# A change to a kernel

A Trainium2 kernel in raw Bass. Each change is traced through the code before it is run; then its result is given, and at the end why.

## The inputs

From the reference program:

~~~python
D_MODEL = 1024
BATCH = 1
SEQ = 256
DEPTH = 1
HEAD_DIM = 64
N_HEADS = D_MODEL // HEAD_DIM
N_HEADS_MOBA = N_HEADS // 2
N_HEADS_DIL = N_HEADS - N_HEADS_MOBA
MOBA_BLOCK = 256
MOBA_TOPK = 3
Q_BLOCK = 128
DILATED_BRANCHES = ((128, 1), (512, 4), (2048, 16))
D_FF = ((8 * D_MODEL // 3 + 255) // 256) * 256
ROPE_THETA = 10000.0
RMS_EPS = 1e-6
NEG_INF = -1e30
ATTN_SCALE = 1.0 / math.sqrt(HEAD_DIM)
kernel_name = "hybrid_moba_dilated_parallel_heads"
_drawn_inputs = setup_inputs
def setup_inputs(seed: int = 0) -> dict:
    key = jax.random.key(seed)
    ks = jax.random.split(key, 12)
    f32 = jnp.float32
    x = jax.random.normal(ks[0], (BATCH, SEQ, D_MODEL), f32)
    attn_norm = 1.0 + 0.02 * jax.random.normal(ks[1], (D_MODEL,), f32)
    w_in = jax.random.normal(ks[2], (D_MODEL, 3 * D_MODEL), f32) * D_MODEL ** -0.5
    moba_out_norm = 1.0 + 0.02 * jax.random.normal(ks[3], (N_HEADS_MOBA * HEAD_DIM,), f32)
    dil_out_norm = 1.0 + 0.02 * jax.random.normal(ks[4], (N_HEADS_DIL * HEAD_DIM,), f32)
    w_out = jax.random.normal(ks[5], (D_MODEL, D_MODEL), f32) * D_MODEL ** -0.5
    ffn_norm = 1.0 + 0.02 * jax.random.normal(ks[6], (D_MODEL,), f32)
    w_gate = jax.random.normal(ks[7], (D_MODEL, D_FF), f32) * D_MODEL ** -0.5
    w_up = jax.random.normal(ks[8], (D_MODEL, D_FF), f32) * D_MODEL ** -0.5
    w_down = jax.random.normal(ks[9], (D_FF, D_MODEL), f32) * D_FF ** -0.5
    final_norm = 1.0 + 0.02 * jax.random.normal(ks[10], (D_MODEL,), f32)
    return {"x": x, "attn_norm": attn_norm, "w_in": w_in,
            "moba_out_norm": moba_out_norm, "dil_out_norm": dil_out_norm,
            "w_out": w_out, "ffn_norm": ffn_norm, "w_gate": w_gate,
            "w_up": w_up, "w_down": w_down, "final_norm": final_norm}
def setup_inputs(seed=0):
    import zlib
    import numpy as np
    out = dict(_drawn_inputs(seed))
    spreads = {}
    factors = {'moba_out_norm': 5.565, 'dil_out_norm': 5.325, 'ffn_norm': 4.907, 'final_norm': 2.935}
    for name, (base, spread) in spreads.items():
        noise = np.random.default_rng([zlib.crc32(name.encode()), seed]).standard_normal(out[name].shape)
        drawn = base * np.exp(spread * noise) if base else spread * noise
        out[name] = __import__('jax').numpy.asarray(drawn.astype(out[name].dtype))
    for name, factor in factors.items():
        out[name] = (out[name] * factor).astype(out[name].dtype)
    return out
~~~

## The kernel

This version passes the check below. Parts that the changes do not touch are left out, as marked.

~~~python
import concourse.bass as bass
from concourse import mybir
from contextlib import ExitStack
SEQ, D_MODEL, HEAD_DIM, D_FF = 256, 1024, 64, 2816
EPS = 1e-6
P = 128
SH = SEQ // P
KT = D_MODEL // P
NB = 512
GW = D_MODEL // 2
GH = GW // HEAD_DIM
HPAIRS = GH // 2
RING = 12
QUAD = 4
NQ = RING // QUAD
FC = 256
NCH = D_FF // FC
FT = FC // P
QKV_BLOCKS = 6 * KT
OUT_BLOCKS = KT * D_MODEL // NB
GU_BLOCKS = KT
DOWN_BLOCKS = FT * D_MODEL // NB
# ... lines 23 to 30 stand in the diff
C_END = C_MASK + 2 * MASK_W
# ... lines 32 to 72 stand in the diff
BANK6 = {item: n for n, item in enumerate(TURNS)}
def attention_tile(u_tile):
    u, r = u_tile // 2, u_tile % 2
# ... lines 76 to 83 stand in the diff
    with ctx:
        def sb(name, shape, dt=f32):
            return ctx.enter_context(nc.sbuf_tensor(name, shape, dt))
        def sem(name):
            return ctx.enter_context(nc.semaphore(name))
        raw = sb("raw", [P, RING, NB])
        w_hi = sb("w_hi", [P, RING, NB], f32r)
# ... lines 91 to 98 stand in the diff
        x_lo = sb("x_lo", [P, KT, SEQ], f32r)
        o_hi = sb("o_hi", [P, KT, SEQ], f32r)
        o_lo = sb("o_lo", [P, KT, SEQ], f32r)
        qk = sb("qk", [P, 2, SH, GW])
        rot = sb("rot", [P, 2, SH, GW])
        rope_a = sb("rope_a", [P, GW])
        rope_b = sb("rope_b", [P, GW])
        vals = sb("vals", [P, 2, SH, GW])
        qkT = sb("qkT", [P, 2, 2, HPAIRS, SEQ])
        probs = sb("probs", [P, 4, NB])
        probsT = sb("probsT", [P, 2, NB])
        o_sb = sb("o_sb", [P, 2, SH, GW])
        neg_max = sb("neg_max", [P, 2, SH, GH])
        sums = sb("sums", [P, 2, SH, GH])
        rsums = sb("rsums", [P, 2, SH, GH])
        junk = sb("junk", [P, D_MODEL], bf16)
        silu = sb("silu", [P, SH, FC])
        hid = sb("hid", [P, SH, FC])
        h_hi = sb("h_hi", [P, FT * SH, P], f32r)
        h_lo = sb("h_lo", [P, FT * SH, P], f32r)
        ssq = sb("ssq", [P, 10])
        ssq2 = sb("ssq2", [P, 10])
        msq = sb("msq", [P, 10])
        rstd = sb("rstd", [P, 10])
        neg_half = sb("neg_half", [P, 10])
        bank = [ctx.enter_context(nc.psum_tensor(f"bank{i}", [P, NB], f32)) for i in range(8)]
# ... lines 125 to 130 stand in the diff
        in_gout = sem("in_gout")
# ... lines 132 to 139 stand in the diff
        xt_lo = sem("xt_lo")
        taken = sem("taken")
        rope_mul = sem("rope_mul")
        rotated = sem("rotated")
        b6_full = sem("b6_full")
# ... lines 145 to 152 left out
        ot_lo = sem("ot_lo")
# ... lines 154 to 156 left out
        rstd_ready = sem("rstd_ready")
        res_done = sem("res_done")
# ... lines 159 to 162 left out
        ht_lo = sem("ht_lo")
        fin_ready = sem("fin_ready")
        out_sent = sem("out_sent")
        RSTD_ORDER = ["attn", "o00", "o01", "o10", "o11", "ffn", "final"]
        rstd_count = {n: i + 1 for i, n in enumerate(RSTD_ORDER)}
# ... lines 168 to 216 stand in the diff
                    sp.dma_start(out[0, s * P:(s + 1) * P, n * NB:(n + 1) * NB],
                                 xs[:, s, n * NB:(n + 1) * NB]).then_inc(out_sent, 16)
            sp.wait_ge(out_sent, 16 * 2 * SH)
        @block.tensor
        def _(pe):
            def three_pass(dst, a_hi, a_lo, slot, first, last):
                w1, w2 = w_hi[:, slot, :], w_lo[:, slot, :]
# ... lines 224 to 231 stand in the diff
                        kt = 2 * j + a
# ... lines 233 to 249 stand in the diff
                    for p in range(HPAIRS):
                        ins = pe.transpose(bank[6][:, p * P:(p + 1) * P], rot[:, qk_i, s, p * P:(p + 1) * P], ident)
                    ins.then_inc(b6_full, 1)
                elif kind == "score":
                    _, g, u = it
                    pe.wait_ge(b6_free, BANK6[("turn", g, 1, 1)] + 1)
# ... lines 256 to 259 left out
                    for i in range(NB // keys):
                        for r in range(2):
                            head = attention_tile(2 * u + r)[1][i]
                            rows = slice(64 * r, 64 * r + 64)
                            ins = pe.matmul(bank[4 + r][:, i * keys:(i + 1) * keys],
                                            qkT[rows, g, 0, head // 2, half * P:(half + 1) * P],
                                            qkT[rows, g, 1, head // 2, 0:keys], start=True, stop=True)
                    ins.then_inc(scored, 1)
                elif kind == "probs":
                    _, g, t = it
                    T = g * SC_TILES + t
                    pe.wait_ge(exp_done, T + 1)
# ... lines 272 to 274 left out
                    ins.then_inc(b6_full, 1)
                elif kind == "values":
# ... lines 277 to 279 left out
                    pe.wait_ge(b6_free, BANK6[("probs", g, t)] + 1)
                    if t == 0:
                        pe.wait_ge(taken, 2 * (3 * g + 2) + 2)
# ... lines 283 to 285 left out
                    for i, head in enumerate(heads):
                        for b in range(kb):
                            at = (i * kb + b) * P
                            ins = pe.matmul(bank[7][:, head * HEAD_DIM:(head + 1) * HEAD_DIM],
                                            probsT[:, T % 2, at:at + P],
                                            vals[:, g, b, head * HEAD_DIM:(head + 1) * HEAD_DIM],
                                            start=(b == 0), stop=(b == kb - 1))
                    ins.then_inc(valued, 1)
                elif kind == "oturn":
# ... lines 295 to 297 left out
                    for k in range(KT // 2):
                        ins = pe.transpose(bank[6][:, k * P:(k + 1) * P], o_sb[:, g, s, k * P:(k + 1) * P], ident)
                    ins.then_inc(b6_full, 1)
                elif kind == "ffnturn":
                    n = it[1]
# ... lines 303 to 346 stand in the diff
                ins.then_inc(blk_done, 1)
# ... lines 348 to 354 stand in the diff
                    for s in range(SH):
# ... lines 356 to 362 stand in the diff
                        pe.wait_ge(ht_lo, c + 1)
# ... lines 364 to 370 stand in the diff
                pe.wait_ge(hid_ready, c * 2)
                for k in range(KT):
# ... lines 373 to 405 stand in the diff
                if squared[0]:
# ... lines 407 to 420 stand in the diff
                    j = it[1]
                    g, w = j // 3, j % 3
                    act.wait_ge(blk_done, j * KT + KT)
                    act.wait_ge(rstd_ready, rstd_count["attn"])
                    for s in range(SH):
                        if w < 2:
                            if g:
                                act.wait_ge(rotated, w * 2 + s + 1)
                            dst = qk[:, w, s, :]
                        else:
                            dst = vals[:, g, s, :]
                        act.activation(dst, bank[2 * (j % 2) + s][:], ACT.Copy,
                                       scale=rstd[:, s:s + 1]).then_inc(taken, 1)
                elif kind == "turn":
                    _, g, qk_i, s = it
                    act.wait_ge(b6_full, BANK6[it] + 1)
                    act.activation(qkT[:, g, qk_i, :, s * P:(s + 1) * P],
                                   bank[6][:].rearrange("p (h s) -> p h s", h=HPAIRS), ACT.Copy,
                                   scale=1.0 if qk_i else HEAD_DIM ** -0.5).then_inc(b6_free, 1)
                elif kind == "score":
                    _, g, u = it
                    for t in (2 * u, 2 * u + 1):
                        half, heads, keys = attention_tile(t)
                        T = g * SC_TILES + t
                        act.wait_ge(max_ready, T + 1)
                        for i, head in enumerate(heads):
                            piece = probs[:, T % 4, i * keys:(i + 1) * keys]
                            ins = act.activation(piece, piece, ACT.Exp, bias=neg_max[:, g, half, head:head + 1],
                                                 scale=-1.0, accum_out=sums[:, g, half, head:head + 1])
                        ins.then_inc(exp_done, 1)
                elif kind == "probs" and it[2] % 2 == 0:
                    T = it[1] * SC_TILES + it[2]
                    act.wait_ge(b6_full, BANK6[it] + 1)
                    if T >= 2:
                        act.wait_ge(valued, T - 1)
                    act.activation(probsT[:, T % 2, :], bank[6][:], ACT.Copy).then_inc(b6_free, 1)
                elif kind == "oturn":
                    _, g, s = it
                    n = g * 2 + s
                    sum_squares(o_sb[:, g, s, :], GW, ssq[:, 2 + n:3 + n])
# ... lines 461 to 476 stand in the diff
                    item(it)
            def gated(c, done, first):
                act.wait_ge(blk_done, done)
                if first:
                    act.wait_ge(rstd_ready, rstd_count["ffn"])
                for s in range(SH):
                    if not first:
                        act.wait_ge(hid_ready, c * 2 + (s - 1))
                    act.activation(silu[:, s, :], bank[4 + s][:, 0:FC], ACT.Silu,
                                   scale=rstd[:, 6 + s:7 + s]).then_inc(silu_done, 1)
# ... lines 487 to 515 stand in the diff
            def split_lo(slot, ready):
                dve.wait_ge(hi_ready, ready)
                dve.tensor_tensor(w_lo[:, slot:slot + 2, :], raw[:, slot:slot + 2, :],
                                  w_hi[:, slot:slot + 2, :].bitcast(f32), ALU.subtract).then_inc(lo_ready, 1)
# ... lines 520 to 558 stand in the diff
                swapped = qk[:, w, s, :].rearrange("p (h a d) -> p h a d", h=GH, a=2)[:, :, ::-1, :]
                cos = tab[:, C_COS + s * HEAD_DIM:C_COS + (s + 1) * HEAD_DIM]
                sin = tab[:, C_SIN + s * HEAD_DIM:C_SIN + (s + 1) * HEAD_DIM]
                dve.wait_ge(taken, 2 * (3 * g + w) + s + 1)
                if n:
                    dve.wait_ge(rotated, n)
                dve.tensor_tensor(rope_a[:].rearrange("p (h d) -> p h d", h=GH), src,
                                  cos.unsqueeze(1).to_broadcast([P, GH, HEAD_DIM]), ALU.mult).then_inc(rope_mul, 1)
                dve.tensor_tensor(rope_b[:].rearrange("p (h a d) -> p h a d", h=GH, a=2), swapped,
                                  sin.rearrange("p (a d) -> p a d", a=2).unsqueeze(1)
                                  .to_broadcast([P, GH, 2, HEAD_DIM // 2]), ALU.mult).then_inc(rope_mul, 1)
                dve.wait_ge(rope_mul, 2 * n + 2)
                if g:
                    dve.wait_ge(b6_full, BANK6[("turn", 0, w, s)] + 1)
                dve.tensor_tensor(rot[:, w, s, :], rope_a[:], rope_b[:], ALU.add).then_inc(rotated, 1)
            def item(it):
                kind = it[0]
                if kind == "take" and it[1] % 3 < 2:
                    if it[1] == 0:
                        dve.wait_ge(in_tab, 16)
                    for s in range(SH):
                        rotate(it[1] // 3, it[1] % 3, s)
                elif kind == "score":
                    _, g, u = it
                    dve.wait_ge(scored, g * 3 + u + 1)
                    for t in (2 * u, 2 * u + 1):
# ... lines 585 to 596 left out
                        ins.then_inc(max_ready, 1)
                elif kind == "probs" and it[2] % 2:
                    T = it[1] * SC_TILES + it[2]
                    dve.wait_ge(b6_full, BANK6[it] + 1)
                    if T >= 2:
                        dve.wait_ge(valued, T - 1)
                    dve.tensor_copy(probsT[:, T % 2, :], bank[6][:]).then_inc(b6_free, 1)
                elif kind == "values" and it[2] in (1, SC_TILES - 1):
# ... lines 605 to 611 left out
                    dve.tensor_tensor(o_sb[:, g, half, :].rearrange("p (h d) -> p h d", h=GH),
                                      bank[7][:].rearrange("p (h d) -> p h d", h=GH),
                                      rsums[:, g, half, :].unsqueeze(2).to_broadcast([P, GH, HEAD_DIM]),
                                      ALU.mult).then_inc(o_ready, 1)
                elif kind == "oturn":
                    _, g, s = it
# ... lines 618 to 624 stand in the diff
                                      ALU.mult).then_inc(b6_free, 1)
                    dve.wait_ge(ot_hi, n + 1)
                    dve.tensor_tensor(o_lo[:, g * 4:g * 4 + 4, s * P:(s + 1) * P],
                                      scaled[:, n % 2, :].rearrange("p (k s) -> p k s", k=4),
                                      o_hi[:, g * 4:g * 4 + 4, s * P:(s + 1) * P].bitcast(f32),
                                      ALU.subtract).then_inc(ot_lo, 1)
                elif kind == "residual":
                    g, n = it[1] // 2, it[1] % 2
                    dve.wait_ge(blk_done, QKV_BLOCKS + 8 * g + 4 * n + 4)
                    for s in range(SH):
                        dve.wait_ge(rstd_ready, rstd_count[f"o{g}{s}"])
                        if g:
                            dve.wait_ge(res_done, 2 * n + s + 1)
                        cols = xs[:, s, n * NB:(n + 1) * NB]
# ... lines 639 to 650 stand in the diff
                for s in range(SH):
                    dve.wait_ge(silu_done, c * 2 + (s + 1))
                    dve.scalar_tensor_tensor(hid[:, s, :], bank[4 + s][:, FC:2 * FC], rstd[:, 6 + s:7 + s],
                                             silu[:, s, :], ALU.mult, ALU.mult).then_inc(hid_ready, 1)
            def hidden_lo(c):
                dve.wait_ge(ht_hi, c + 1)
# ... lines 657 to 690 stand in the diff
                                             ALU.mult, ALU.mult).then_inc(fin_ready, 1)
        @block.gpsimd
        def _(pool):
            pool.memset(neg_half[:], -0.5).then_inc(consts_ready, 1)
            pool.wait_ge(consts_ready, 1)
            made = [0]
            def link(ins):
                made[0] += 1
                ins.then_inc(msq_step, 1)
                pool.wait_ge(msq_step, made[0])
            def inverse_rms(cols, width, squares, parts):
                pool.wait_ge(sq_done, squares)
                c = slice(*cols)
                src = ssq[:, c]
                if parts == 2:
                    link(pool.tensor_tensor(ssq[:, c], ssq[:, c], ssq2[:, c], ALU.add))
                link(pool.tensor_scalar(msq[:, c], src, 1.0 / width, EPS, ALU.mult, ALU.add))
                pool.tensor_tensor(rstd[:, c], msq[:, c], neg_half[:, c], ALU.pow).then_inc(rstd_ready, 1)
            inverse_rms((0, 2), D_MODEL, 2, 1)
# ... lines 710 to 716 stand in the diff
    from concourse.bass_utils import run_bass_kernel_spmd
    table = np.zeros((P, C_END), np.float32)
    table[:, C_ID:C_ID + P] = np.eye(P)
    inv_freq = np.float32(10000.0) ** (-np.arange(0, HEAD_DIM, 2, dtype=np.float32) / np.float32(HEAD_DIM))
    ang = np.arange(SEQ, dtype=np.float32)[:, None] * inv_freq[None, :].astype(np.float32)
    half = HEAD_DIM // 2
    for s in range(SH):
        a = ang[s * P:(s + 1) * P]
        c0, s0 = C_COS + s * HEAD_DIM, C_SIN + s * HEAD_DIM
        table[:, c0:c0 + half] = table[:, c0 + half:c0 + HEAD_DIM] = np.cos(a)
        table[:, s0 + half:s0 + HEAD_DIM] = np.sin(a)
        table[:, s0:s0 + half] = -np.sin(a)
    t, k = np.arange(SEQ)[:, None], np.arange(SEQ)[None, :]
    rel = t - k
    seen = [(rel >= 0).astype(int), sum(((rel >= 0) & (rel <= w) & (rel % d == 0)).astype(int)
                                        for w, d in ((128, 1), (512, 4), (2048, 16)))]
    for g in range(2):
        m = np.where(seen[g] > 0, np.log(np.maximum(seen[g], 1)), -1e30).astype(np.float32)
        m0 = C_MASK + g * MASK_W
# ... lines 736 to 746 stand in the diff
    r = run_bass_kernel_spmd(nc, [arrays], core_ids=[0])
    return r.results[0]["out_0"]
~~~

## The check

Each version is built for the chip and then run in the instruction-level simulator with its race detector on. The run must end, and the outputs must be finite and agree with the reference within bounds. A version can fail by a data race, a semaphore race, a deadlock, NaN or inf, wrong values, a read of memory that it has not written, or a refusal by the build. The simulator fills memory that was never written with NaN and refuses most reads of bytes that still belong to an earlier tile.

## Change 1, to the kernel above

~~~diff
--- before.py
+++ after.py
@@ -23,8 +23,10 @@
 STEP_BLOCKS = GU_BLOCKS + DOWN_BLOCKS
 FFN0 = QKV_BLOCKS + OUT_BLOCKS
 STEP1 = FFN0 + GU_BLOCKS
+LAG = 4
 BLOCKS = FFN0 + NCH * STEP_BLOCKS
 PAIRS = BLOCKS // 2
+P0 = (STEP1 + RING - LAG) // 2
 SC_TILES = 6
 C_ID, C_COS, C_SIN, C_MASK = 0, P, P + SH * HEAD_DIM, P + 2 * SH * HEAD_DIM
 MASK_W = P + SEQ
@@ -32,41 +34,42 @@
 G_ATTN, G_MIX, G_FFN, G_END = 0, KT, 2 * KT, 3 * KT
 PLAN = {
     7: [("take", 0)],
-    11: [("turn", 0, 0, 0)],
-    12: [("turn", 0, 0, 1)],
+    12: [("turn", 0, 0, 0)],
+    14: [("turn", 0, 0, 1)],
     15: [("take", 1)],
-    19: [("turn", 0, 1, 0)],
-    20: [("turn", 0, 1, 1), ("score", 0, 0)],
-    22: [("score", 0, 1)],
-    23: [("take", 2), ("probs", 0, 0)],
-    24: [("probs", 0, 1), ("values", 0, 0)],
-    25: [("values", 0, 1), ("score", 0, 2)],
-    26: [("probs", 0, 2)],
-    27: [("probs", 0, 3), ("values", 0, 2)],
-    28: [("values", 0, 3)],
-    29: [("probs", 0, 4)],
-    30: [("probs", 0, 5), ("values", 0, 4)],
-    31: [("values", 0, 5), ("take", 3)],
-    33: [("oturn", 0, 0)],
-    35: [("turn", 1, 0, 0)],
-    36: [("turn", 1, 0, 1)],
-    38: [("oturn", 0, 1)],
-    39: [("take", 4)],
-    43: [("turn", 1, 1, 0)],
-    44: [("turn", 1, 1, 1), ("score", 1, 0)],
-    46: [("score", 1, 1)],
-    47: [("take", 5), ("probs", 1, 0)],
-    48: [("probs", 1, 1), ("values", 1, 0)],
-    49: [("values", 1, 1), ("score", 1, 2)],
-    50: [("probs", 1, 2)],
+    20: [("turn", 0, 1, 0)],
+    21: [("turn", 0, 1, 1)],
+    22: [("score", 0, 0)],
+    23: [("take", 2)],
+    24: [("score", 0, 1)],
+    25: [("probs", 0, 0)],
+    26: [("probs", 0, 1), ("values", 0, 0)],
+    27: [("values", 0, 1), ("score", 0, 2)],
+    28: [("probs", 0, 2)],
+    29: [("probs", 0, 3), ("values", 0, 2)],
+    30: [("values", 0, 3)],
+    31: [("probs", 0, 4), ("take", 3)],
+    32: [("probs", 0, 5), ("values", 0, 4)],
+    33: [("values", 0, 5)],
+    34: [("oturn", 0, 0)],
+    36: [("turn", 1, 0, 0)],
+    37: [("turn", 1, 0, 1)],
+    39: [("take", 4), ("oturn", 0, 1)],
+    44: [("turn", 1, 1, 0)],
+    45: [("turn", 1, 1, 1), ("score", 1, 0)],
+    47: [("score", 1, 1), ("take", 5)],
+    48: [("probs", 1, 0)],
+    49: [("probs", 1, 1), ("values", 1, 0)],
+    50: [("values", 1, 1), ("score", 1, 2), ("probs", 1, 2)],
     51: [("probs", 1, 3), ("values", 1, 2), ("residual", 0)],
-    52: [("values", 1, 3), ("probs", 1, 4), ("oturn", 1, 0)],
-    53: [("probs", 1, 5), ("values", 1, 4)],
-    54: [("values", 1, 5)],
-    55: [("residual", 1), ("oturn", 1, 1)],
+    52: [("values", 1, 3), ("oturn", 1, 0)],
+    53: [("probs", 1, 4)],
+    54: [("probs", 1, 5), ("values", 1, 4)],
+    55: [("values", 1, 5), ("residual", 1), ("oturn", 1, 1)],
     59: [("residual", 2)],
-    62: [("ffnturn", 0), ("ffnturn", 1)],
-    63: [("residual", 3), ("ffnturn", 2), ("ffnturn", 3)],
+    61: [("ffnturn", 0)],
+    62: [("ffnturn", 1)],
+    63: [("residual", 3)],
 }
 STEPS = [(i, item) for i in range(FFN0) for item in PLAN.get(i, [])]
 TURNS = [item for _, item in STEPS if item[0] in ("turn", "probs", "oturn")]
@@ -76,8 +79,7 @@
     if u == 0:
         return 0, [2 * i + r for i in range(4)], P
     return 1, [4 * (u - 1) + 2 * i + r for i in range(2)], SEQ
-def build(nc, x, w_in, w_out, w_gate, w_up, w_down, attn_norm, moba_norm, dil_norm, ffn_norm,
-          final_norm, table, out):
+def build(nc, x, x_turned, weights, gains, final_norm, table, out):
     f32, f32r, bf16 = mybir.dt.float32, mybir.dt.float32r, mybir.dt.bfloat16
     ALU, ACT = mybir.AluOpType, mybir.ActivationFunctionType
     ctx = ExitStack()
@@ -91,8 +93,8 @@
         w_lo = sb("w_lo", [P, RING, NB], f32r)
         xs = sb("xs", [P, SH, D_MODEL])
         tab = sb("tab", [P, C_END])
-        gain_rows = sb("gain_rows", [G_END, P])
         gain = sb("gain", [P, G_END])
+        xT = sb("xT", [P, KT, SEQ])
         gain_out = sb("gain_out", [P, D_MODEL])
         scaled = sb("scaled", [P, 2, NB])
         x_hi = sb("x_hi", [P, KT, SEQ], f32r)
@@ -125,6 +127,8 @@
         ident = tab[:, C_ID:C_ID + P]
         raw_full = [sem(f"raw_full{i}") for i in range(NQ)]
         in_x = [sem(f"in_x{s}") for s in range(SH)]
+        in_xT = [sem(f"in_xT{j}") for j in range(KT // 2)]
+        raw_first = sem("raw_first")
         in_gain = sem("in_gain")
         in_ident = sem("in_ident")
         in_tab = sem("in_tab")
@@ -132,8 +136,6 @@
         hi_ready = sem("hi_ready")
         lo_ready = sem("lo_ready")
         blk_done = sem("blk_done")
-        gain_pe = sem("gain_pe")
-        gain_ready = sem("gain_ready")
         xt_pe = sem("xt_pe")
         xt_gained = sem("xt_gained")
         xt_hi = sem("xt_hi")
@@ -168,49 +170,29 @@
         block = ctx.enter_context(nc.Block())
         @block.sync
         def _(sp):
-            sp.dma_start(xs[:, 0, :], x[0, 0:P, :]).then_inc(in_x[0], 16)
-            def quad(q, count, pieces):
-                if not isinstance(q, int) or q >= NQ:
-                    sp.wait_ge(lo_ready, count * 2 - 4)
-                pos = pieces[0]
-                for slot, cols, src in pieces[1]:
-                    sp.dma_start(raw[:, slot[0]:slot[1], cols[0]:cols[1]], src).then_inc(raw_full[pos], 16)
-            def rows(w, k0, k1, c0, width):
-                return w[k0 * P:k1 * P, c0:c0 + width].rearrange("(k p) n -> p k n", p=P)
-            for q in range(FFN0 // QUAD):
-                s0 = q % NQ * QUAD
-                if q < QKV_BLOCKS // QUAD:
-                    j, k0 = q // 2, q % 2 * QUAD
-                    w, c0 = w_in, (j % 3) * D_MODEL + (j // 3) * GW
-                else:
-                    t = q - QKV_BLOCKS // QUAD
-                    w, k0, c0 = w_out, t // 2 * QUAD, t % 2 * NB
-                quad(q, q, (q % NQ, [((s0 + 2 * h, s0 + 2 * h + 2), (0, NB),
-                                      rows(w, k0 + 2 * h, k0 + 2 * h + 2, c0, NB)) for h in range(2)]))
-                if q == 2:
-                    sp.dma_start(tab[:, P:C_END], table[:, P:C_END]).then_inc(in_tab, 16)
-                if q == 12:
-                    sp.dma_start(gain_out[:], final_norm.partition_broadcast(P)).then_inc(in_gout, 16)
-            def gate_up(c, q, count, pos):
-                for h in range(2):
-                    quad(q, count + h, (pos + h, [
-                        (((pos + h) * QUAD, (pos + h + 1) * QUAD), (g * FC, g * FC + FC),
-                         w[h * QUAD * P:(h + 1) * QUAD * P, bass.ds(c * FC, FC)]
-                         .rearrange("(k p) n -> p k n", p=P))
-                        for g, w in enumerate((w_gate, w_up))]))
-            def down(c, q, count, pos):
-                if not isinstance(q, int) or q >= NQ:
-                    sp.wait_ge(lo_ready, count * 2 - 4)
-                for t in range(FT):
-                    sp.dma_start(
-                        raw[:, pos * QUAD + 2 * t:pos * QUAD + 2 * t + 2, :].rearrange("p a n -> p (a n)"),
-                        w_down[bass.ds(c * FC + t * P, P), :]).then_inc(raw_full[pos], 16)
-            gate_up(0, FFN0 // QUAD, FFN0 // QUAD, 1)
-            with sp.Fori(1, NCH) as c:
-                gate_up(c, c, c * NQ + (STEP1 // QUAD - NQ), 0)
-                down(c - 1, c, c * NQ + (STEP1 // QUAD - NQ + 2), 2)
-            last = (BLOCKS - DOWN_BLOCKS) // QUAD
-            down(NCH - 1, last, last, 0)
+            def load_xT(j):
+                sp.dma_start(xT[:, 2 * j:2 * j + 2, :], x_turned[:, 2 * j:2 * j + 2, :]).then_inc(in_xT[j], 16)
+            def quad(q, pos):
+                sp.dma_start(raw[:, pos * QUAD:(pos + 1) * QUAD, :].rearrange("p b n -> p (b n)"),
+                             weights[bass.ds(q, 1), :, :].rearrange("q p n -> (q p) n")).then_inc(raw_full[pos], 16)
+            load_xT(0)
+            sp.dma_start(raw[:, 0:2, :].rearrange("p b n -> p (b n)"), weights[0, :, 0:2 * NB]).then_inc(raw_first, 16)
+            load_xT(1)
+            sp.dma_start(raw[:, 2:4, :].rearrange("p b n -> p (b n)"),
+                         weights[0, :, 2 * NB:4 * NB]).then_inc(raw_full[0], 16)
+            load_xT(2)
+            quad(1, 1)
+            load_xT(3)
+            quad(2, 2)
+            for s in range(SH):
+                sp.dma_start(xs[:, s, :], x[0, s * P:(s + 1) * P, :]).then_inc(in_x[s], 16)
+            with sp.Fori(1, BLOCKS // RING) as r:
+                for pos in range(NQ):
+                    sp.wait_ge(lo_ready, r * (RING // 2) + (2 * pos + 2 - RING // 2))
+                    quad(r * NQ + pos, pos)
+            for q in range(BLOCKS // RING * NQ, BLOCKS // QUAD):
+                sp.wait_ge(lo_ready, 2 * q - 4)
+                quad(q, q % NQ)
             for s in range(SH):
                 for n in range(2):
                     sp.wait_ge(fin_ready, 2 * s + n + 1)
@@ -224,8 +206,7 @@
                 pe.matmul(dst, a_hi, w1, start=first, stop=False)
                 pe.matmul(dst, a_hi, w2, start=False, stop=False)
                 return pe.matmul(dst, a_lo, w1, start=False, stop=last)
-            def x_turn(n):
-                j = n % 4
+            def x_turn(j):
                 dst = bank[4 + j]
                 for a in range(2):
                     for s in range(SH):
@@ -233,17 +214,12 @@
                         ins = pe.transpose(dst[:, a * SEQ + s * P:a * SEQ + (s + 1) * P],
                                            xs[:, s, kt * P:(kt + 1) * P], ident)
                 ins.then_inc(xt_pe, 1)
-            pe.wait_ge(in_ident, 16)
-            pe.wait_ge(in_gain, 16 * 4)
-            pe.transpose(bank[0][:, 0:G_END], gain_rows[:], tab[0:G_END, C_ID:C_ID + G_END]).then_inc(gain_pe, 1)
-            for s in range(SH):
-                pe.wait_ge(in_x[s], 16)
-            for n in range(4):
-                x_turn(n)
             def item(it):
                 kind = it[0]
                 if kind == "turn":
                     _, g, qk_i, s = it
+                    if it == TURNS[0]:
+                        pe.wait_ge(in_ident, 16)
                     pe.wait_ge(rotated, g * 4 + qk_i * 2 + s + 1)
                     if BANK6[it]:
                         pe.wait_ge(b6_free, BANK6[it])
@@ -303,44 +279,57 @@
                     pe.wait_ge(res_done, 6 + 2 * (n // 2))
                     if n == 2:
                         pe.wait_ge(b6_free, len(TURNS))
-                    x_turn(4 + n)
-            def proj_block(i):
-                if i % 2 == 0:
+                    x_turn(n)
+            def qkv_block(i):
+                j, k = i // KT, i % KT
+                if k % 2 == 0:
                     pe.wait_ge(lo_ready, i // 2 + 1)
-                if i < QKV_BLOCKS:
-                    j, k = i // KT, i % KT
-                    if j == 0 and k % 2 == 0:
-                        pe.wait_ge(xt_lo, k // 2 + 1)
-                    if j == 0 and k == 0:
-                        pe.wait_ge(gain_ready, 1)
-                    if j >= 2 and k == 0:
-                        pe.wait_ge(taken, 2 * (j - 2) + 2)
-                    a_hi, a_lo, b0, first, last = x_hi, x_lo, 2 * (j % 2), k == 0, k == KT - 1
-                else:
-                    t = i - QKV_BLOCKS
-                    g, n, kk = t // 8, t // 4 % 2, t % 4
-                    k = g * 4 + kk
-                    if t % 8 == 0:
-                        pe.wait_ge(ot_lo, 2 * g + 2)
-                    if kk == 0:
-                        if g == 0:
-                            pe.wait_ge(taken, 10 + 2 * n)
-                        else:
-                            pe.wait_ge(res_done, 2 * n + 2)
-                    a_hi, a_lo, b0, first, last = o_hi, o_lo, 2 * n, kk == 0, kk == 3
+                if j == 0:
+                    pe.wait_ge(xt_lo, k + 1)
+                if j >= 2 and k == 0:
+                    pe.wait_ge(taken, 2 * (j - 2) + 2)
                 for s in range(SH):
                     cols = slice(s * P, (s + 1) * P)
-                    ins = three_pass(bank[b0 + s][:], a_hi[:, k, cols], a_lo[:, k, cols], i % RING, first, last)
+                    ins = three_pass(bank[2 * (j % 2) + s][:], x_hi[:, k, cols], x_lo[:, k, cols], i % RING,
+                                     k == 0, k == KT - 1)
                 ins.then_inc(blk_done, 1)
-            for i in range(FFN0):
-                proj_block(i)
+            def out_block(i, s):
+                t = i - QKV_BLOCKS
+                g, n, kk = t // 8, t // 4 % 2, t % 4
+                if s == 0 and kk % 2 == 0:
+                    pe.wait_ge(lo_ready, i // 2 + 1)
+                if n == 0 and kk == 0:
+                    pe.wait_ge(ot_lo, 2 * g + s + 1)
+                if kk == 0:
+                    if g == 0:
+                        pe.wait_ge(taken, 8 + 2 * n + s + 1)
+                    else:
+                        pe.wait_ge(res_done, 2 * n + s + 1)
+                k, cols = g * 4 + kk, slice(s * P, (s + 1) * P)
+                ins = three_pass(bank[2 * n + s][:], o_hi[:, k, cols], o_lo[:, k, cols], i % RING, kk == 0, kk == 3)
+                if s == SH - 1:
+                    ins.then_inc(blk_done, 1)
+            for i in range(QKV_BLOCKS):
+                qkv_block(i)
                 for it in PLAN.get(i, []):
                     item(it)
+            for i in range(QKV_BLOCKS, QKV_BLOCKS + OUT_BLOCKS // 2):
+                for s in range(SH):
+                    out_block(i, s)
+                for it in PLAN.get(i, []):
+                    item(it)
+            for i in range(QKV_BLOCKS + OUT_BLOCKS // 2, FFN0, QUAD):
+                for s in range(SH):
+                    for b in range(QUAD):
+                        out_block(i + b, s)
+                        if s == SH - 1:
+                            for it in PLAN.get(i + b, []):
+                                item(it)
             def gate_up(pair0, k, slot, first_chunk):
                 if k % 2 == 0:
                     pe.wait_ge(lo_ready, pair0 + (k // 2 + 1))
                     if first_chunk:
-                        pe.wait_ge(xt_lo, 4 + k // 2 + 1)
+                        pe.wait_ge(xt_lo, KT + k // 2 + 1)
                 for s in range(SH):
                     cols = slice(s * P, (s + 1) * P)
                     ins = three_pass(bank[4 + s][:], x_hi[:, k, cols], x_lo[:, k, cols], slot, k == 0, k == KT - 1)
@@ -348,7 +337,7 @@
             def turn_hidden(c, c_is_zero):
                 pe.wait_ge(hid_ready, c * 2 + 2)
                 if c_is_zero:
-                    pe.wait_ge(xt_gained, 8)
+                    pe.wait_ge(xt_gained, 4)
                 else:
                     pe.wait_ge(ht_lo, c)
                 for t in range(FT):
@@ -356,7 +345,7 @@
                         ins = pe.transpose(bank[6][:, (t * SH + s) * P:(t * SH + s + 1) * P],
                                            hid[:, s, t * P:(t + 1) * P], ident)
                 ins.then_inc(ht_pe, 1)
-            def down(c, pair0, slot0, first, last):
+            def down(c, pair0, slot0, first):
                 for t in range(FT):
                     pe.wait_ge(lo_ready, pair0 + (t + 1))
                     if t == 0:
@@ -364,7 +353,7 @@
                     for n in range(2):
                         for s in range(SH):
                             ins = three_pass(bank[2 * n + s][:], h_hi[:, t * SH + s, :], h_lo[:, t * SH + s, :],
-                                             slot0 + 2 * t + n, first and t == 0, last and t == FT - 1)
+                                             slot0 + 2 * t + n, first and t == 0, False)
                         ins.then_inc(blk_done, 1)
             def step(c, first=False):
                 pair0 = c * (STEP_BLOCKS // 2) + (STEP1 - STEP_BLOCKS) // 2
@@ -373,33 +362,46 @@
                     gate_up(pair0, k, k, False)
                     if k == 1:
                         turn_hidden(c - 1, first)
-                down(c - 1, pair0 + GU_BLOCKS // 2, GU_BLOCKS, first, False)
+                down(c - 1, pair0 + GU_BLOCKS // 2, GU_BLOCKS, first)
+            pe.wait_ge(xt_gained, 2)
             for k in range(KT):
                 gate_up(FFN0 // 2, k, (FFN0 + k) % RING, True)
+                if k == 1:
+                    item(("ffnturn", 2))
+                    item(("ffnturn", 3))
             pe.wait_ge(res_done, 8)
             step(1, first=True)
             with pe.Fori(2, NCH) as c:
                 step(c)
             turn_hidden(NCH - 1, False)
-            down(NCH - 1, (BLOCKS - DOWN_BLOCKS) // 2, 0, False, True)
+            pe.wait_ge(lo_ready, PAIRS)
+            pe.wait_ge(ht_lo, NCH)
+            for s in range(SH):
+                for n in range(2):
+                    for t in range(FT):
+                        ins = three_pass(bank[2 * n + s][:], h_hi[:, t * SH + s, :], h_lo[:, t * SH + s, :],
+                                         2 * t + n, False, t == FT - 1)
+                    ins.then_inc(blk_done, 1)
         @block.scalar
         def _(act):
+            act.dma_start(gain[:], gains[:, :]).then_inc(in_gain, 16)
             act.dma_start(tab[:, 0:P], table[:, 0:P]).then_inc(in_ident, 16)
-            for g0, vec in ((G_ATTN, attn_norm), (G_MIX, moba_norm), (G_MIX + 4, dil_norm), (G_FFN, ffn_norm)):
-                n = vec.shape[0] // P
-                act.dma_start(gain_rows[g0:g0 + n, :], vec.rearrange("(k p) -> k p", p=P)).then_inc(in_gain, 16)
-            act.dma_start(xs[:, 1, :], x[0, P:SEQ, :]).then_inc(in_x[1], 16)
+            act.dma_start(tab[:, P:C_END], table[:, P:C_END]).then_inc(in_tab, 16)
             def split_hi(slot, pos, quad_round, done):
-                act.wait_ge(raw_full[pos], quad_round)
+                if quad_round is not None:
+                    act.wait_ge(raw_full[pos], quad_round)
                 if done is not None:
                     act.wait_ge(blk_done, done)
                 act.activation(w_hi[:, slot:slot + 2, :], raw[:, slot:slot + 2, :], ACT.Copy).then_inc(hi_ready, 1)
             def split_pair(p):
                 q = p // 2
-                split_hi(2 * p % RING, q % NQ, 32 * (q // NQ + 1), 2 * p - 10 if p >= RING // 2 else None)
+                if p == 0:
+                    act.wait_ge(raw_first, 16)
+                split_hi(2 * p % RING, q % NQ, 16 * (q // NQ + 1) if p else None,
+                         2 * p - 10 if p >= RING // 2 else None)
             def xt_upper(n):
                 act.wait_ge(xt_gained, n + 1)
-                act.activation(x_hi[:, 2 * (n % 4):2 * (n % 4) + 2, :].rearrange("p k s -> p (k s)"),
+                act.activation(x_hi[:, 2 * n:2 * n + 2, :].rearrange("p k s -> p (k s)"),
                                scaled[:, n % 2, :], ACT.Copy).then_inc(xt_hi, 1)
             squared = [0]
             def sum_squares(src, width, dst):
@@ -407,14 +409,20 @@
                     act.wait_ge(sq_done, squared[0])
                 squared[0] += 1
                 act.activation(junk[:, 0:width], src, ACT.Square, accum_out=dst).then_inc(sq_done, 1)
-            split_pair(0)
-            for n in range(4):
-                xt_upper(n)
-                split_pair(n + 1)
+            act.wait_ge(in_gain, 16)
+            for n in range(KT // 2):
+                act.wait_ge(in_xT[n], 16)
+                for k in (2 * n, 2 * n + 1):
+                    act.activation(x_hi[:, k, :], xT[:, k, :], ACT.Copy,
+                                   scale=gain[:, G_ATTN + k:G_ATTN + k + 1]).then_inc(xt_hi, 1)
+                split_pair(n)
             for s in range(SH):
                 act.wait_ge(in_x[s], 16)
                 sum_squares(xs[:, s, :], D_MODEL, ssq[:, s:s + 1])
-            split_pair(5)
+            def residual_squares(n):
+                for s in range(SH):
+                    act.wait_ge(res_done, 4 + 2 * n + s + 1)
+                    sum_squares(xs[:, s, n * NB:(n + 1) * NB], NB, (ssq2 if n else ssq)[:, 6 + s:7 + s])
             def item(it):
                 kind = it[0]
                 if kind == "take":
@@ -461,16 +469,13 @@
                     act.wait_ge(b6_free, BANK6[it] + 1)
                     act.activation(o_hi[:, g * 4:g * 4 + 4, s * P:(s + 1) * P],
                                    scaled[:, n % 2, :].rearrange("p (k s) -> p k s", k=4), ACT.Copy).then_inc(ot_hi, 1)
-                elif kind == "residual" and it[1] >= 2:
-                    n = it[1] - 2
-                    for s in range(SH):
-                        act.wait_ge(res_done, 4 + 2 * n + s + 1)
-                        sum_squares(xs[:, s, n * NB:(n + 1) * NB], NB, (ssq2 if n else ssq)[:, 6 + s:7 + s])
+                elif kind == "residual" and it[1] == 2:
+                    residual_squares(0)
                 elif kind == "ffnturn":
-                    xt_upper(4 + it[1])
+                    xt_upper(it[1])
             for i in range(FFN0):
                 if i % 2:
-                    split_pair((i + 11) // 2)
+                    split_pair((i - 1 + RING - LAG) // 2)
                 for it in PLAN.get(i, []):
                     if it[0] == "oturn":
                         act.wait_ge(o_ready, it[1] * 2 + it[2] + 1)
@@ -487,29 +492,34 @@
             def hidden_hi(c):
                 act.wait_ge(ht_pe, c + 1)
                 act.activation(h_hi[:].rearrange("p a s -> p (a s)"), bank[6][:], ACT.Copy).then_inc(ht_hi, 1)
+            split_pair(36)
+            split_pair(37)
+            item(("ffnturn", 2))
+            item(("ffnturn", 3))
+            residual_squares(1)
             split_pair(38)
             split_pair(39)
-            split_pair(40)
+            act.dma_start(gain_out[:], final_norm.partition_broadcast(P)).then_inc(in_gout, 16)
             gated(0, STEP1, True)
-            split_pair(41)
             def step(c, pairs):
                 def split(m):
                     if m < pairs:
-                        split_hi(2 * m, m // 2, c * 32 + 32 * (STEP1 // RING + 1), c * STEP_BLOCKS + (FFN0 - 4 + 2 * m + 2))
+                        q = (P0 + m) // 2
+                        split_hi(2 * (P0 + m) % RING, q % NQ, c * 16 + 16 * (q // NQ),
+                                 c * STEP_BLOCKS + (2 * (P0 + m) - 10 - STEP_BLOCKS))
                 split(0)
                 hidden_hi(c - 1)
-                split(1)
-                split(2)
+                for m in range(1, 5):
+                    split(m)
                 gated(c, c * STEP_BLOCKS + (STEP1 - STEP_BLOCKS + GU_BLOCKS), False)
-                for m in range(3, 6):
-                    split(m)
+                split(5)
             with act.Fori(1, NCH - 1) as c:
                 step(c, 6)
-            step(NCH - 1, 2)
+            step(NCH - 1, 4)
             hidden_hi(NCH - 1)
-            for n in range(2):
-                for s in range(SH):
-                    act.wait_ge(res_done, 8 + 2 * n + s + 1)
+            for s in range(SH):
+                for n in range(2):
+                    act.wait_ge(res_done, 8 + 2 * s + n + 1)
                     sum_squares(xs[:, s, n * NB:(n + 1) * NB], NB, (ssq2 if n else ssq)[:, 8 + s:9 + s])
         @block.vector
         def _(dve):
@@ -520,39 +530,28 @@
             def split_pair(p):
                 split_lo(2 * p % RING, p + 1)
             def xt_scale(n):
-                col = (G_FFN if n >= 4 else G_ATTN) + 2 * (n % 4)
+                col = G_FFN + 2 * n
                 dve.wait_ge(xt_pe, n + 1)
-                if n in (4, 5):
-                    dve.wait_ge(ot_lo, n - 1)
-                elif n >= 2:
-                    dve.wait_ge(xt_lo, n - 1)
+                if n < 2:
+                    dve.wait_ge(ot_lo, n + 3)
+                else:
+                    dve.wait_ge(xt_lo, KT + n - 1)
                 dve.tensor_tensor(scaled[:, n % 2, :].rearrange("p (k s) -> p k s", k=2),
-                                  bank[4 + n % 4][:].rearrange("p (k s) -> p k s", k=2),
+                                  bank[4 + n][:].rearrange("p (k s) -> p k s", k=2),
                                   gain[:, col:col + 2].unsqueeze(2).to_broadcast([P, 2, SEQ]),
                                   ALU.mult).then_inc(xt_gained, 1)
             def xt_lower(n):
-                dst = slice(2 * (n % 4), 2 * (n % 4) + 2)
-                dve.wait_ge(xt_hi, n + 1)
+                dst = slice(2 * n, 2 * n + 2)
+                dve.wait_ge(xt_hi, KT + n + 1)
                 dve.tensor_tensor(x_lo[:, dst, :].rearrange("p k s -> p (k s)"), scaled[:, n % 2, :],
                                   x_hi[:, dst, :].bitcast(f32).rearrange("p k s -> p (k s)"),
                                   ALU.subtract).then_inc(xt_lo, 1)
-            dve.wait_ge(gain_pe, 1)
-            dve.tensor_copy(gain[:], bank[0][:, 0:G_END]).then_inc(gain_ready, 1)
-            dve.wait_ge(gain_ready, 1)
-            xt_scale(0)
-            split_pair(0)
-            xt_scale(1)
-            xt_lower(0)
-            split_pair(1)
-            xt_scale(2)
-            xt_lower(1)
-            split_pair(2)
-            xt_scale(3)
-            xt_lower(2)
-            split_pair(3)
-            xt_lower(3)
-            split_pair(4)
-            split_pair(5)
+            for n in range(KT // 2):
+                for k in (2 * n, 2 * n + 1):
+                    dve.wait_ge(xt_hi, k + 1)
+                    dve.scalar_tensor_tensor(x_lo[:, k, :], xT[:, k, :], gain[:, G_ATTN + k:G_ATTN + k + 1],
+                                             x_hi[:, k, :].bitcast(f32), ALU.mult, ALU.subtract).then_inc(xt_lo, 1)
+                split_pair(n)
             def rotate(g, w, s):
                 n = g * 4 + w * 2 + s
                 src = qk[:, w, s, :].rearrange("p (h d) -> p h d", h=GH)
@@ -618,7 +617,8 @@
                     n = g * 2 + s
                     col = G_MIX + 4 * g
                     dve.wait_ge(b6_full, BANK6[it] + 1)
-                    dve.wait_ge(*((ot_lo, n - 1) if n >= 2 else (xt_lo, n + 3)))
+                    if n >= 2:
+                        dve.wait_ge(ot_lo, n - 1)
                     dve.tensor_tensor(scaled[:, n % 2, :].rearrange("p (k s) -> p k s", k=4),
                                       bank[6][:].rearrange("p (k s) -> p k s", k=4),
                                       gain[:, col:col + 4].unsqueeze(2).to_broadcast([P, 4, P]),
@@ -639,12 +639,11 @@
                         dve.scalar_tensor_tensor(cols, bank[2 * n + s][:], rstd[:, 2 + 2 * g + s:3 + 2 * g + s], cols,
                                                  ALU.mult, ALU.add).then_inc(res_done, 1)
                 elif kind == "ffnturn":
-                    n = 4 + it[1]
-                    xt_scale(n)
-                    xt_lower(n)
+                    xt_scale(it[1])
+                    xt_lower(it[1])
             for i in range(FFN0):
                 if i % 2:
-                    split_pair((i + 11) // 2)
+                    split_pair((i - 1 + RING - LAG) // 2)
                 for it in PLAN.get(i, []):
                     item(it)
             def multiply(c):
@@ -657,34 +656,35 @@
                 dve.tensor_tensor(h_lo[:].rearrange("p a s -> p (a s)"), bank[6][:],
                                   h_hi[:].bitcast(f32).rearrange("p a s -> p (a s)"),
                                   ALU.subtract).then_inc(ht_lo, 1)
+            split_pair(36)
+            split_pair(37)
+            item(("ffnturn", 2))
+            item(("ffnturn", 3))
             split_pair(38)
             split_pair(39)
-            split_pair(40)
             multiply(0)
-            split_pair(41)
             def step(c, pairs):
                 def split(m):
                     if m < pairs:
-                        split_lo(2 * m, c * (STEP_BLOCKS // 2) + (STEP1 // 2 + m + 1))
+                        split_lo(2 * (P0 + m) % RING, c * (STEP_BLOCKS // 2) + (P0 + m + 1 - STEP_BLOCKS // 2))
                 split(0)
                 hidden_lo(c - 1)
-                split(1)
-                split(2)
+                for m in range(1, 5):
+                    split(m)
                 multiply(c)
-                for m in range(3, 6):
-                    split(m)
+                split(5)
             with dve.Fori(1, NCH - 1) as c:
                 step(c, 6)
-            step(NCH - 1, 2)
+            step(NCH - 1, 4)
             hidden_lo(NCH - 1)
-            dve.wait_ge(blk_done, BLOCKS)
-            for n in range(2):
-                for s in range(SH):
+            for s in range(SH):
+                for n in range(2):
                     cols = xs[:, s, n * NB:(n + 1) * NB]
+                    dve.wait_ge(blk_done, BLOCKS - 4 + 2 * s + n + 1)
                     dve.tensor_tensor(cols, bank[2 * n + s][:], cols, ALU.add).then_inc(res_done, 1)
             dve.wait_ge(in_gout, 16)
-            dve.wait_ge(rstd_ready, rstd_count["final"])
             for s in range(SH):
+                dve.wait_ge(rstd_ready, rstd_count["final"] + s)
                 for n in range(2):
                     cols = xs[:, s, n * NB:(n + 1) * NB]
                     dve.scalar_tensor_tensor(cols, cols, rstd[:, 8 + s:9 + s], gain_out[:, n * NB:(n + 1) * NB],
@@ -710,7 +710,8 @@
             for n in range(4):
                 inverse_rms((2 + n, 3 + n), GW, 3 + n, 1)
             inverse_rms((6, 8), D_MODEL, 10, 2)
-            inverse_rms((8, 10), D_MODEL, 14, 2)
+            for s in range(SH):
+                inverse_rms((8 + s, 9 + s), D_MODEL, 12 + 2 * s, 2)
 def kernel(**inputs):
     import numpy as np
     import concourse.bacc as bacc
@@ -736,11 +737,34 @@
         table[:, m0:m0 + P] = m[:P, :P]
         table[:, m0 + P:m0 + MASK_W] = m[P:, :]
     nc = bacc.Bacc("TRN2", target_bir_lowering=False, num_devices=1)
-    names = ["x", "w_in", "w_out", "w_gate", "w_up", "w_down", "attn_norm", "moba_out_norm",
-             "dil_out_norm", "ffn_norm", "final_norm"]
+    get = {n: np.ascontiguousarray(a) for n, a in inputs.items()}
+    def quads(w):
+        return [np.concatenate(list(w[i:i + QUAD]), axis=1) for i in range(0, len(w), QUAD)]
+    loads = []
+    for j in range(6):
+        c0 = (j % 3) * D_MODEL + (j // 3) * GW
+        loads += quads(get["w_in"][:, c0:c0 + NB].reshape(KT, P, NB))
+    for g in range(2):
+        for n in range(2):
+            loads += quads(get["w_out"][g * GW:(g + 1) * GW, n * NB:(n + 1) * NB].reshape(4, P, NB))
+    def gate_up(c):
+        cols = slice(c * FC, (c + 1) * FC)
+        return quads(np.concatenate([get["w_gate"][:, cols], get["w_up"][:, cols]], axis=1).reshape(KT, P, NB))
+    def down(c):
+        w = get["w_down"][c * FC:(c + 1) * FC].reshape(FT, P, 2, NB).transpose(0, 2, 1, 3)
+        return quads(w.reshape(FT * 2, P, NB))
+    loads += gate_up(0)
+    for c in range(1, NCH):
+        loads += gate_up(c) + down(c - 1)
+    loads += down(NCH - 1)
+    x = get["x"]
+    x_turned = x[0].T.reshape(KT, P, SEQ).transpose(1, 0, 2)
+    gains = np.concatenate([get[n].reshape(-1, P) for n in ("attn_norm", "moba_out_norm", "dil_out_norm",
+                                                            "ffn_norm")]).T
     arrays, args = {}, []
-    for name, a in [(n, np.ascontiguousarray(inputs[n])) for n in names] + [("table", table)]:
-        arrays[f"in_{name}"] = a
+    for name, a in (("x", x), ("x_turned", x_turned), ("weights", np.stack(loads)), ("gains", gains),
+                    ("final_norm", get["final_norm"]), ("table", table)):
+        a = arrays[f"in_{name}"] = np.ascontiguousarray(a)
         args.append(nc.dram_tensor(f"in_{name}", a.shape, mybir.dt.from_np(a.dtype), kind="ExternalInput").ap())
     args.append(nc.dram_tensor("out_0", (1, SEQ, D_MODEL), mybir.dt.float32, kind="ExternalOutput").ap())
     build(nc, *args)
~~~

### Trace

1. Hunks in order.
- Constants: `LAG`, `P0`; `PLAN` reordered, which renumbers `BANK6`.
- `build` signature; `gain_rows` out, `xT` in; semaphores `in_xT`, `raw_first` in, `gain_pe`, `gain_ready` out.
- SP: packed quads, one DMA of 16 each from quad 1 on.
- PE: gain turn and first x turns out; `out_block` by half; ffnturns 2 and 3 moved; last down block ordered by `s`.
- ACT: gain, table and `gain_out` DMAs; `x_hi` from `xT`; split positions; squares.
- DVE: `x_lo` from `xT`; splits; final order.
- Pool: two final `inverse_rms` calls. Host: packed arrays.

2. Constants: FFN0=64, STEP1=72, BLOCKS=64+11·12=196, PAIRS=98, P0=40. Host loads: 12+4+2+10·3+1=49 quads=196/4. `quads` concatenates four [128,512] blocks along columns, matching `"p b n -> p (b n)"`. `down` transposes to (t,n,p,col), so block 2t+n fits `slot0 + 2 * t + n`. `w_out` order g, n, kk fits `t // 8`, `t // 4 % 2`, `t % 4`. Gains are 8+4+4+8=24 columns, as G_END. `args` follow the new signature.

3. Space, since `xT` adds 8192 bytes. Per partition in bytes: raw, w_hi, w_lo 73728; xs 8192; tab 1152·4=4608; xT 8192; gain_out 4096; scaled 4096; x_hi, x_lo, o_hi, o_lo 32768; qk, rot 16384; rope 4096; vals 8192; qkT 16384; probs 8192; probsT 4096; o_sb 8192; junk 2048; silu, hid, h_hi, h_lo 8192. Sum 211456. Three statistics 384, gain 96, five 40-byte rows 200 (320 if padded to 64): at most 212256. The Trainium skill gives about 208 KiB usable on trn2. About 600 bytes remain. It fits, narrowly.

4. Does a quad overwrite raw too soon? In `Fori(1, 16)`, quad 3r+pos waits `6r+2pos-4`: r=1,pos=0 waits 2 (both pairs of quad 0); r=15,pos=2 waits 90, quad 47; quad 48 waits 92. All equal 2q-4. `lo_ready` follows `hi_ready`, so both readers are done.

5. Can different DMAs meet one `raw_full` wait? Pair 0 waits `raw_first` 16, pair 1 `raw_full[0]` 16. The second increment on `raw_full[0]` comes from quad 3, issued after lo_ready 2, hence after ACT met 16. Each `in_xT` has its own semaphore. The full 16 is waited, as the Trainium skill's DMA page requires. Closed.

6. Ring slots. `split_pair(p)` waits blk_done 2p-10, which frees blocks 2p-12 and 2p-11. Pairs 0..3 come first, the loop gives (i+7)//2 for odd i: 4 to 35, then 36..39. In steps, m=0..5 give slots 8,10,0,2,4,6 and q 20,20,21,21,22,22. c=1,m=0: raw_full[2] ≥ 16+96=112, seven quads (2,5,…,20): right. blk_done 12+70-12=70=2·40-10. DVE waits hi_ready 41. c=9 ends at pair 93; c=10 makes 94..97, total 98.

7. Does the steady order hang? ACT split 38 waits 66, met after gate_up k=1; its ffnturns before that need xt_gained 3 and 4, whose PE turns also follow k=1 and wait only res_done 8 and b6_free. Pairs 32..35 already serve all of chunk 0. Step 1 on PE needs pairs 36..39, ready before `gated(0)`. ACT splits 1..4 wait 72,74,76,78, reached at k up to 5, then gated waits 80. Split 5 (pair 45) waits 80 too. `down(0)` needs pairs 40,41: ready. Next gate_up needs 42..45: ready. The last step needs 90..95, and the tail waits for 98. No cycle.

8. First projection: ACT waits `in_gain` and `in_xT[n]`, writes x_hi; DVE waits xt_hi k+1 and forms `xT*gain - x_hi`; PE waits xt_lo k+1. Gain reaches DVE through xt_hi. `scalar_tensor_tensor` takes a [P,1] fp32 scalar and all operands are SBUF: legal. The identity wait is at TURNS[0], before any PE transpose. xs has lost its PE `in_x` wait: does a residual add read it early? ACT waits in_x, then sq_done, Pool rstd, and DVE waits rstd o00: ordered.

9. PLAN. Probs(0,0) at 25 follows score 22; (0,2) at 28 follows score 24; (0,4) at 31 follows 27. `probsT`: T waits valued T-1: T=4 at 31 needs values(0,2) at 29; T=5 at 32 needs 30; T=8 at 50 needs values(1,0) at 49; T=9 at 51 needs 50; T=10 at 53 needs 51; T=11 at 54 needs 52. `probs` slot reuse: T=4,5 at 27 after transposes at 25,26; T=10,11 at 50 after 48,49. At 50 every engine meets score before probs(1,2), whose exp came at 47. The waits in `score` and `probs` that guard these slots are left out, but the order admits them.

10. Takes stay at their block ends: take 3 at 31, take 4 at 39 with blk_done 40, take 5 at 47. ACT take 4 waits rotated 3,4; DVE rotate waits b6_full of turn(0,1,s), at 20,21. Oturns: (0,0) at 34 after values(0,1) at 27; (0,1) at 39 after values(0,5) at 33; (1,0) at 52; (1,1) at 55, after values(1,5) in the same list.

11. Out blocks by half. Block 48 waits taken 9,10 for banks 0,1 and ot_lo 1,2; block 52 taken 11,12. Group 56: s=0 waits ot_lo 3 and res_done 1, lo_ready up to 30; s=1 waits ot_lo 4, from the oturn PE already issued at 55. blk_done rises only at s=1, after s=0 read the same slots in PE order, which the Trainium skill states for matmuls. Ffnturn 0 at 61 needs res_done 6 from residual 2, which waits 60: reached before group 60.

12. Are banks and `scaled` free for ffnturns? Turns 0,1 use banks 4,5; gate_up waits xt_gained 2. Turn 2 waits b6_free for bank 6; turn_hidden waits xt_gained 4. Bank 7's last DVE read makes o_ready; PE's own wait in oturn is left out, but res_done 8 follows that read on DVE. `scaled` slots: n=0,1 wait ot_lo 3,4; n=2 waits xt_lo 9, n=3 waits 10. xt_lower waits xt_hi 8+n+1. Right.

13. Tail. blk_done is 192 before; PE adds one per (s,n); DVE waits 193..196 in that order, reading bank 2n+s while PE writes another bank. ACT squares wait res_done 9..12; sq_done 11,12 then 13,14 match Pool's `12 + 2 * s`. `rstd_count["final"] + s` is 7, 8. FFN squares are 7,8 then 9,10 against Pool's 10. `fin_ready` order is s then n, as SP expects. gain_out has `in_gout`.

14. Weighing: no fault was found. The riskiest access is the refill of `raw` by whole quads in the SP loop, closed by `sp.wait_ge(lo_ready, r * (RING // 2) + (2 * pos + 2 - RING // 2))`. The remaining doubts are the about 600 bytes of SBUF slack and the omitted attention waits. The forecast is a pass.

Verdict before the run: it passes the check (chance of passing: 86 in 100).

### Result

The version passed the check.

## Why change 1 passed

A near version failed with a data race:

~~~text
PsumBankConflict: PSUM bank conflict (core 0): PE WRITE(bank5) and the earlier DVE READ(bank5) both use PSUM bank 5, partitions 0-31, and nothing orders them: the earlier instruction is DVE instruction #162 and engine PE is only synchronized with DVE instructions through #161.
Prior Instruction I-1756 : DVE TensorTensor wait:S[ot_lo]>=4 out=[dt.float32@scaled_set+512:[[1024, 128], [1, 512]]] in=[dt.float32@bank5_set:[[512, 128], [1, 512]], dt.float32@gain_set+18:[[24, 128], [1, 2], [0, 256]]] op=AluOpType.mult  update:S[xt_gained]++1
[cut]
~~~

From that version to this one:

~~~diff
--- before.py
+++ after.py
@@ -364,4 +364,5 @@
                         turn_hidden(c - 1, first)
                 down(c - 1, pair0 + GU_BLOCKS // 2, GU_BLOCKS, first)
+            pe.wait_ge(xt_gained, 2)
             for k in range(KT):
                 gate_up(FFN0 // 2, k, (FFN0 + k) % RING, True)
~~~

The place that could most easily break is the hand-over of banks 4 and 5 from the FFN x turns to the first gate and up block. PE's `x_turn(0)` and `x_turn(1)` write `bank[4 + j]`; DVE's `xt_scale` reads those banks as `bank[4 + n][:]` and then increments `xt_gained`. `gate_up` next writes `bank[4 + s][:]`.

Its other wait, `pe.wait_ge(xt_lo, KT + k // 2 + 1)`, asks at k=0 only for xt_lo 9. That follows `xt_lower(0)`, hence the read of bank 4, but not `xt_scale(1)`, the read of bank 5. The added `pe.wait_ge(xt_gained, 2)` covers both reads before the first matmul.

The near version lacks exactly that line. Its message names a PE write of bank5 against a DVE TensorTensor reading bank5 into scaled with gain column 18 (`G_FFN + 2`, n=1) and updating xt_gained. PE was synchronized only through DVE #161, one instruction short of #162.

The deciding rule is the PSUM page's: two engines on one bank and quadrant need ordering, since the hardware does not arbitrate. Before the change all four ffnturns preceded gate_up; that old xt_lo wait at k=0 alone did not cover bank 5 either, but x turn 6 on PE waited `res_done`, which follows residual 3 on DVE, after the earlier scales.

The trace in hindsight. The forecast was right. Step 12 decided it, with "Turns 0,1 use banks 4,5; gate_up waits xt_gained 2", which is the ordering the near version lacks, although step 14 named the refill of `raw` as the riskiest access. Step 3's total, recounted, is 211456 plus 384, 96 and at most 320, so 212256 bytes, about 600 under what is usable; the successful build settles that doubt. Step 9 leaned on left-out lines, the waits in score and probs; the pass settles those for the simulator only.

To carry over. When PE transposes feeding a block are moved next to matmuls that reuse their PSUM banks, check that PE's wait covers the other engine's last read of each bank, and not just the first bank's consumer.
